# Modulated transformer block: attention and SSM branches, then a gated convolutional FFN

A Trainium2 kernel in Tile, and a series of changes to it. Each change is traced through the code, then its result is given.

The kernel streams weight blocks through a `plan` of `raw` tiles, splits each into a high and a low float32r part on ScalarE and VectorE, and accumulates three products per block in the PSUM tag `mm`. `go()` walks the plan step by step, runs callbacks that `later()` placed in `agenda`, and lets `run_bg` issue pieces of generators for setup, the scan, the q/k preparation and attention. Modulation items mostly sit between weight items; `mod_block` accumulates in the single-slot PSUM tag `m1`, which attention also uses, and `mod_sum` accumulates in an SBUF tile. Large activations share seven slots of the tag `e8`, and `late` and `ffn` pools hold later tiles. `drain()` and `flush()` complete generators and callbacks before their results are used, and the tracked dependencies order the engines.

## The inputs

The reference program's inputs, by name, type and shape:

~~~text
x: float32 [1, 256, 2048]
c: float32 [1, 2048]
positions: int32 [1, 256]
w_mod: float32 [1, 2048, 12288]
b_mod: float32 [1, 12288]
norm1_g: float32 [1, 2048]
w_in: float32 [1, 2048, 8192]
q_norm_g: float32 [1, 128]
k_norm_g: float32 [1, 128]
ssm_lambda_re: float32 [1, 64, 64]
ssm_lambda_im: float32 [1, 64, 64]
ssm_log_dt: float32 [1, 64]
ssm_b_re: float32 [1, 64, 64, 16]
ssm_b_im: float32 [1, 64, 64, 16]
ssm_c_re: float32 [1, 64, 16, 64]
ssm_c_im: float32 [1, 64, 16, 64]
ssm_d: float32 [1, 1024]
w_glu: float32 [1, 1024, 1024]
b_glu: float32 [1, 1024]
w_attn_br: float32 [1, 1024, 2048]
w_ssm_br: float32 [1, 1024, 2048]
w_out: float32 [1, 2048, 2048]
norm2_g: float32 [1, 2048]
w_up: float32 [1, 2048, 11264]
conv_w: float32 [1, 3, 11264]
conv_b: float32 [1, 11264]
w_down: float32 [1, 5632, 2048]
~~~

## The kernel

This version passes the check below. Parts that the changes do not touch are left out, as marked.

~~~python
import math
from contextlib import ExitStack
import numpy as np
import concourse.bass as bass
import concourse.tile as tile
from concourse import mybir
from concourse._compat import with_exitstack
F32 = mybir.dt.float32
F32R = mybir.dt.float32r
I32 = mybir.dt.int32
AF = mybir.ActivationFunctionType
ALU = mybir.AluOpType
AX = mybir.AxisListType
PSUM = bass.MemoryType.PSUM
D = 2048
S = 256
H = 8
DH = 128
HID = 5632
EPS = 1e-6
NEG = -1e30
RND = 12582912.0
def _parts(value, bits, n):
    out = []
    for i in range(n - 1):
        e = math.floor(math.log2(abs(value))) + 1
        q = 2.0 ** (e - bits)
        p = math.floor(value / q) * q
        out.append(p)
        value -= p
    out.append(float(np.float32(value)))
    return out
def constants():
    ident = np.eye(128, dtype=np.float32)
    tri = np.where(np.arange(128)[None, :] <= np.arange(128)[:, None], 0.0, NEG).astype(np.float32)
    mask = np.concatenate([tri, np.zeros((128, 128), np.float32), tri], axis=1)
    par = ((np.arange(128)[:, None] // 64) == ((np.arange(128)[None, :] // 16) % 2)).astype(np.float32)
    half = DH // 2
    inv = (10000.0 ** (-np.arange(half) / half)).astype(np.float32)
    return np.ascontiguousarray(np.concatenate(
        [ident, mask, par, par.T, np.broadcast_to(inv, (128, half))], axis=1))
class Count:
    def __init__(self, engine, price):
        self._engine, self._price, self.time = engine, price, 0.0
    def __getattr__(self, name):
        f = getattr(self._engine, name)
        def call(out, *a, **k):
            self.time += self._price(name, out, a, k)
            return f(out, *a, **k)
        return call
def _free(ap):
    n = 1
    for d in ap.shape[1:]:
        n *= d
    return n
def _dve_price(name, out, a, k):
    src = a[0] if a and hasattr(a[0], "shape") else out
    n = max(_free(out), _free(src))
    fast = name in ("tensor_scalar", "tensor_copy", "memset")
    return 0.065 + n / (1700.0 if fast else 950.0)
def _pe_price(name, out, a, k):
    rhs = a[1]
    n = _free(rhs)
    if name == "transpose":
        return 0.11
    if rhs.dtype == F32R:
        return 0.002 + n * 0.000418
    cols = out.shape[0]
    return (0.002 + n * 0.00167) / (4 if cols == 32 else 1) + 0.01
@with_exitstack
def block_kernel(ctx: ExitStack, tc: tile.TileContext, I, out):
    nc = tc.nc
    V, PE = Count(nc.vector, _dve_price), Count(nc.tensor, _pe_price)
    A, DMA = nc.scalar, nc.sync
    const = ctx.enter_context(tc.tile_pool(name="const", bufs=1))
    wp = ctx.enter_context(tc.tile_pool(name="wp", bufs=1))
    act = ctx.enter_context(tc.tile_pool(name="act", bufs=1))
    sm = ctx.enter_context(tc.tile_pool(name="sm", bufs=2))
    ps = ctx.enter_context(tc.tile_pool(name="ps", bufs=1, space=PSUM))
    def mm_tile(shape, name):
        return ps.tile(shape, F32, name=name, tag="mm", bufs=2)
    def bu_tile(shape, name):
        return ps.tile(shape, F32, name=name, tag="bu", bufs=1)
    def py_tile(shape, name):
        return ps.tile(shape, F32, name=name, tag="py", bufs=1)
    def m1_tile(shape, name):
        return ps.tile(shape, F32, name=name, tag="m1", bufs=1)
    def e8(name, dt=F32, shape=(128, 8, 256)):
        return act.tile(list(shape), dt, name=name, tag="e8", bufs=7)
    def w4(name, shape, dt=F32):
        return sm.tile(list(shape), dt, name=name, tag="w4", bufs=2)
    def wsrc(w, kb, c0):
        return w.rearrange("(k p) n -> p k n", p=128)[:, 2 * kb:2 * kb + 2, c0:c0 + 512]
    RAW = 5
    plan = []
    loaded = []
    place = {"load": 0}
    def load_next():
        kind, src, _ = plan[place["load"]]
        raw = wp.tile([128, 2, 512], F32, name="raw", tag="raw", bufs=RAW)
        DMA.dma_start(raw, src)
        loaded.append(raw)
        place["load"] += 1
    def load_until(i):
        while place["load"] <= i and place["load"] < len(plan):
            load_next()
    bg = []
    agenda = {}
    clock = {"step": 0}
    def later(n, fn):
        agenda.setdefault(clock["step"] + n, []).append(fn)
    def run_bg(force=False):
        V.time = max(V.time, PE.time - 3.0)
        for g in list(bg):
            while V.time < PE.time:
                try:
                    next(g)
                except StopIteration:
                    bg.remove(g)
                    break
    def drain(g):
        for _ in g:
            pass
        if g in bg:
            bg.remove(g)
    hi_lo = {}
    def split_hi(i):
        hi = wp.tile([128, 2, 512], F32R, name="whi", tag="whi", bufs=3)
        A.copy(hi, loaded[i])
        hi_lo[i] = [hi, None]
    def split_lo(i):
        lo = wp.tile([128, 2, 512], F32R, name="wlo", tag="wlo", bufs=3)
        V.tensor_sub(lo, loaded[i], hi_lo[i][0].bitcast(F32))
        hi_lo[i][1] = lo
        loaded[i] = None
    weights = []
    done = {"plan": 0, "hi": 0}
    def add_weights(src, fn):
        weights.append(len(plan))
        plan.append(("w", src, fn))
    def add_mod(src, fn):
        plan.append(("m", src, fn))
    def go():
        while done["plan"] < len(plan):
            i = done["plan"]
            kind, _, fn = plan[i]
            if kind == "m":
                load_until(min(i + RAW - 1, len(plan) - 1))
                fn(loaded[i])
                loaded[i] = None
                done["plan"] += 1
                continue
            n = weights.index(i, max(0, done["hi"] - 4))
            while done["hi"] <= n + 2 and done["hi"] < len(weights):
                load_until(weights[done["hi"]])
                split_hi(weights[done["hi"]])
                split_lo(weights[done["hi"]])
                done["hi"] += 1
            load_until(min(i + RAW - 1, len(plan) - 1))
            fn(*hi_lo.pop(i))
            for f in agenda.pop(clock["step"], []):
                f()
            run_bg()
            clock["step"] += 1
            done["plan"] += 1
    def flush():
        while agenda:
            clock["step"] = min(agenda)
            for f in agenda.pop(clock["step"]):
                f()
    def chan_block(name, w, c0, kbs, act_hi, act_lo, post, k0=0, w0=None):
        st = {}
        def step(u, hi, lo):
            if u == 0:
                st["p"] = mm_tile([128, 4, 256], name)
            p = st["p"]
            for m in range(4):
                ms = slice(128 * m, 128 * m + 128)
                for k in range(2):
                    kk = k0 + 2 * u + k
                    first = u == 0 and k == 0
                    PE.matmul(p[:, m], hi[:, k, ms], act_hi(kk), start=first and m % 2 == 0,
                              stop=False, skip_group_check=True)
                    PE.matmul(p[:, m], hi[:, k, ms], act_lo(kk), start=False, stop=False,
                              skip_group_check=True)
                    PE.matmul(p[:, m], lo[:, k, ms], act_hi(kk), start=False,
                              stop=u == kbs - 1 and k == 1, skip_group_check=True)
            if u == kbs - 1:
                later(1, lambda: post(p))
        for u in range(kbs):
            add_weights(wsrc(w, (w0 if w0 is not None else k0 // 2) + u, c0),
                        lambda hi, lo, u=u: step(u, hi, lo))
    def tok_block(name, w, c0, kbs, act_hi, act_lo, post, k0=0):
        st = {}
        def step(u, hi, lo):
            if u == 0:
                st["p"] = mm_tile([128, 2, 512], name)
            p = st["p"]
            for k in range(2):
                kk = k0 + 2 * u + k
                for t in range(2):
                    ts = slice(128 * t, 128 * t + 128)
                    PE.matmul(p[:, t], act_hi(kk)[:, ts], hi[:, k], start=(u == 0 and k == 0), stop=False)
                    PE.matmul(p[:, t], act_hi(kk)[:, ts], lo[:, k], start=False, stop=False)
                    PE.matmul(p[:, t], act_lo(kk)[:, ts], hi[:, k], start=False,
                              stop=(u == kbs - 1 and k == 1))
            if u == kbs - 1:
                later(1, lambda: post(p))
        for u in range(kbs):
            add_weights(wsrc(w, k0 // 2 + u, c0), lambda hi, lo, u=u: step(u, hi, lo))
    cst = const.tile([128, 832], F32, name="cst")
    scr = [e8("scr", shape=(128, 2048)), e8("scr", shape=(128, 2048))]
    used = [0, 0]
    def take(i, n, *shape, dt=F32):
        size = int(np.prod(shape))
        a = scr[i][0:n, used[i]:used[i] + size]
        used[i] += size
        assert used[i] <= 2048
        a = a if dt == F32 else a.bitcast(dt)
        if len(shape) == 2:
            a = a.rearrange("p (a b) -> p a b", b=shape[1])
        if len(shape) == 3:
            a = a.rearrange("p (a b c) -> p a b c", b=shape[1], c=shape[2])
        return a
# ... lines 225 to 241 left out
    ones = const.tile([128, 128], F32, name="ones")
    nc.gpsimd.memset(ones, 1.0)
    cpad = const.tile([128, 16, 32], F32, name="cpad")
    nc.gpsimd.memset(cpad, 0.0)
    vec = const.tile([128, 3, 128], F32, name="vec")
# ... lines 247 to 256 left out
    def rsqrt(y, v, t):
        V.tensor_scalar(y.bitcast(I32), v.bitcast(I32), -0.5, 1597463007.0, op0=ALU.mult, op1=ALU.add)
        for _ in range(3):
            V.scalar_tensor_tensor(t, y, -0.5, y, op0=ALU.mult, op1=ALU.mult)
            V.tensor_mul(t, t, v)
            V.scalar_tensor_tensor(y, t, 1.5, y, op0=ALU.add, op1=ALU.mult)
    two_pi = 2.0 * math.pi
    def reduce_2pi(x, k):
        for period, parts in ((two_pi * 8192.0, _parts(two_pi * 8192.0, 8, 6)),
                              (two_pi, _parts(two_pi, 10, 4)),
                              (two_pi, _parts(two_pi, 10, 4))):
            V.tensor_scalar(k, x, 1.0 / period, RND, op0=ALU.mult, op1=ALU.add)
            V.tensor_scalar(k, k, RND, None, op0=ALU.subtract)
            for c in parts:
                V.scalar_tensor_tensor(x, k, -c, x, op0=ALU.mult, op1=ALU.add)
        V.tensor_scalar(x, x, math.pi, -math.pi, op0=ALU.min, op1=ALU.max)
    def sincos(s, c, x, k):
        V.scalar_tensor_tensor(k, x, -1.0, x, op0=ALU.mult, op1=ALU.max)
        V.tensor_scalar(k, k, -1.0, math.pi / 2, op0=ALU.mult, op1=ALU.add)
        A.activation(s, x, AF.Sin)
        A.activation(c, k, AF.Sin)
    def exp_exact(y, x, k, r, ki):
# ... lines 279 to 281 left out
        l1, l2 = _parts(math.log(2.0), 16, 2)
        V.scalar_tensor_tensor(r, k, -l1, x, op0=ALU.mult, op1=ALU.add)
        V.scalar_tensor_tensor(r, k, -l2, r, op0=ALU.mult, op1=ALU.add)
        V.tensor_scalar(y, r, 1.0 / 40320.0, None, op0=ALU.mult)
        for i in range(7, 0, -1):
            V.scalar_tensor_tensor(y, y, 1.0 / math.factorial(i), r, op0=ALU.add, op1=ALU.mult)
        V.tensor_scalar(y, y, 1.0, None, op0=ALU.add)
        V.tensor_scalar(k, k, 126.0, 0.0, op0=ALU.add, op1=ALU.max)
        V.tensor_scalar(ki, k, 8388608.0, None, op0=ALU.mult)
        V.tensor_mul(y, y, ki.bitcast(F32))
        V.tensor_scalar(y, y, 2.0, None, op0=ALU.mult)
    w_mod = I["w_mod"][0]
    def mod_block(part, j, finish):
        st = {}
        def step(kb, raw):
            if kb == 0:
                st["p"] = m1_tile([128, 512], "modp")
            for k in range(2):
                r0 = 32 * (2 * (kb % 2) + k)
                PE.matmul(st["p"][r0:r0 + 32], cpad[:, 2 * kb + k], raw[:, k], start=kb < 2, stop=kb >= 6,
                          tile_position=(0, r0))
            if kb == 7:
                rows = sm.tile([128, 512], F32, name="rows", tag="rows", bufs=1)
                A.copy(rows, st["p"])
                finish(rows)
        return [(wsrc(w_mod, kb, D * part + 512 * j), lambda raw, kb=kb: step(kb, raw)) for kb in range(8)]
    def cols_of(rows, part, j, dst):
        p = m1_tile([128, 4, 128], "modt")
        for m in range(4):
            PE.transpose(p[:, m], rows[:, 128 * m:128 * m + 128], ident)
        V.tensor_reduce(dst[:, 4 * j:4 * j + 4], p[:, :, 0:128:32], axis=AX.X, op=ALU.add)
        V.tensor_add(dst[:, 4 * j:4 * j + 4], dst[:, 4 * j:4 * j + 4],
                     b_mod[:, 16 * part + 4 * j:16 * part + 4 * j + 4])
    def mod_sum(part, j, dst, acc_tile):
        c0 = D * part + 512 * j
        st = {}
        def step(kb, raw):
            if kb == 0:
                st["a"] = acc_tile()
                nc.gpsimd.memset(st["a"], 0.0)
                nc.gpsimd.dma_start(st["a"][0:1], I["b_mod"][:, c0:c0 + 512])
            for k in range(2):
                V.scalar_tensor_tensor(st["a"], raw[:, k], cpad[:, 2 * kb + k, 0:1], st["a"],
                                       op0=ALU.mult, op1=ALU.add)
            if kb == 7:
                def finish():
                    p = m1_tile([128, 512], "modb")
                    PE.matmul(p, ones, st["a"], start=True, stop=True)
                    A.copy(dst[:, 512 * j:512 * j + 512], p)
                later(2, finish)
        return [(wsrc(w_mod, kb, c0), lambda raw, kb=kb: step(kb, raw)) for kb in range(8)]
    sh1 = const.tile([128, 16], F32, name="sh1")
    a1 = const.tile([128, 16], F32, name="a1")
    sh2 = const.tile([128, 16], F32, name="sh2")
    a2 = const.tile([128, 16], F32, name="a2")
    def scale_cols(dst, g, j):
        s = slice(4 * j, 4 * j + 4)
        V.scalar_tensor_tensor(dst[:, s], dst[:, s], 1.0, g[:, s], op0=ALU.add, op1=ALU.mult)
    ss = sm.tile([128, 2, 2], F32, name="ss", tag="ss")
    v2 = sm.tile([128, 2], F32, name="v2", tag="v2")
    r2 = sm.tile([128, 2], F32, name="r2", tag="r2")
    t2 = sm.tile([128, 2], F32, name="t2", tag="t2")
    xT = []
    def norm1():
        for j in range(2):
            for t in range(2):
                junk = w4("junk", (128, 1024))
                A.activation(junk, x0[j][:, t], AF.Square, accum_out=ss[:, t, j:j + 1])
        V.tensor_add(v2, ss[:, :, 0], ss[:, :, 1])
        V.tensor_scalar(v2, v2, 1.0 / D, EPS, op0=ALU.mult, op1=ALU.add)
        rsqrt(r2, v2, t2)
        for j in range(2):
            for t in range(2):
                V.tensor_scalar(x0[j][:, t], x0[j][:, t], r2[:, t:t + 1], None, op0=ALU.mult)
        for j in range(2):
            xT.append(e8("xT"))
            for q in range(2):
                p = mm_tile([128, 4, 256], "xps")
                for m in range(4):
                    for t in range(2):
                        c0 = 512 * q + 128 * m
                        PE.transpose(p[:, m, 128 * t:128 * t + 128], x0[j][:, t, c0:c0 + 128], ident)
                A.copy(xT[j][:, 4 * q:4 * q + 4], p)
    hT = [act.tile([128, 16, 256], F32R, name="hThi", tag="hThi"),
          act.tile([128, 16, 256], F32R, name="hTlo", tag="hTlo")]
    h_hi = lambda k: hT[0][:, k]
    h_lo = lambda k: hT[1][:, k]
    def make_h(j):
        for k in range(4 * j, 4 * j + 4):
            xk = xT[k // 8][:, k % 8]
            V.tensor_scalar(xk, xk, a1[:, k:k + 1], sh1[:, k:k + 1], op0=ALU.mult, op1=ALU.add)
            A.copy(hT[0][:, k], xk)
            V.tensor_sub(hT[1][:, k], xk, hT[0][:, k].bitcast(F32))
    def mod1(j):
        def sc(rows):
            cols_of(rows, 1, j, a1)
            scale_cols(a1, norm1_g, j)
        def sh(rows):
            cols_of(rows, 0, j, sh1)
            make_h(j)
        return mod_block(1, j, sc) + mod_block(0, j, sh)
    ssm_ctx = ExitStack()
    sp = ssm_ctx.enter_context(tc.tile_pool(name="ssm", bufs=1))
    Z = {}
    def setup():
# ... lines 387 to 391 left out
        P = {n: take(1, 32, 128) for n in ("lr", "li", "mag", "x", "k", "cos", "sin", "t", "cre", "cim", "den")}
# ... lines 393 to 426 left out
        bsrc = [sp.tile([32, 128, 16], F32, name="bsrc", tag="s8", bufs=2) for _ in range(2)]
# ... lines 428 to 445 left out
        pt = sp.tile([128, 5, 32], F32, name="spt")
# ... lines 447 to 450 left out
        for i in range(2):
            ta = const.tile([128, 2, 128], F32, name=f"ta{i}")
            tb = const.tile([128, 2, 128], F32, name=f"tb{i}")
# ... lines 454 to 463 left out
        def square():
            t0, t1 = tw[0][:, :, 0], tw[1][:, :, 0]
            V.tensor_mul(t0, pw[:, 0], pw[:, 0])
            V.tensor_mul(t1, pw[:, 1], pw[:, 1])
            V.scalar_tensor_tensor(pw[:, 1], pw[:, 0], 2.0, pw[:, 1], op0=ALU.mult, op1=ALU.mult)
            V.tensor_sub(pw[:, 0], t0, t1)
# ... lines 470 to 486 left out
        for n in ("rc", "rs", "ns", "gc", "gs", "d0", "d16"):
            Z[n] = sp.tile([128, 32, 16], F32, name="z_" + n)
# ... lines 489 to 512 left out
        bx2 = sp.tile([128, 2, 32, 2, 16], F32, name="bx", tag="s8", bufs=2)
        for i in range(2):
# ... lines 515 to 525 left out
            dst = sp.tile([128, 8, 128], F32, name=f"z_b{i}")
# ... lines 527 to 534 left out
        for i, n in enumerate(("ssm_c_re", "ssm_c_im")):
# ... lines 536 to 541 left out
            dst = sp.tile([128, 8, 128], F32, name=f"z_c{i}")
# ... lines 543 to 552 left out
        Z["conv_w"] = const.tile([128, 3, 88], F32, name="conv_w")
        V.tensor_copy(Z["conv_w"], p[:, :, 0:88])
        yield 0
    def ssm_scan(u):
        s1 = sp.tile([128, 2, 2, 2, 256], F32, name="s1", tag="s8", bufs=2)
        s2 = sp.tile([128, 2, 2, 2, 256], F32, name="s2", tag="s8", bufs=2)
        w, z, q, x = s1[:, 0], s1[:, 1], s2[:, 0], s2[:, 1]
        st = {}
        def enter(n):
            ct, b = divmod(n, 2)
            st["bu"] = bu_tile([128, 2, 2, 256], "bu")
            for t in range(2):
                r0 = 64 * b + 32 * t
                for i in range(2):
                    PE.matmul(st["bu"][:, t, i], Z["b"][i][r0:r0 + 32, ct], u[r0:r0 + 32, ct],
                              start=True, stop=True, tile_position=(r0, 0))
        def leave(n):
            ct, b = divmod(n, 2)
            if b == 0:
                st["py"] = py_tile([128, 256], "py")
            py = st["py"]
            for j, (cn, a) in enumerate((("cre", lambda t: z[:, t, 0]), ("cre", lambda t: q[:, t, 1]),
                                         ("cim", lambda t: q[:, t, 0]), ("cim", lambda t: z[:, t, 1]))):
                for t in range(2):
                    r0 = 64 * b + 32 * t
                    PE.matmul(py[r0:r0 + 32], Z[cn][:, ct, r0:r0 + 32], a(t), start=j == 0, stop=j == 3,
                              tile_position=(0, r0))
        def finish(n):
            ct, b = divmod(n, 2)
            if b == 1:
                V.scalar_tensor_tensor(u[:, ct], u[:, ct], ssm_d[:, ct:ct + 1], st["py"],
                                       op0=ALU.mult, op1=ALU.add)
                A.activation(u[:, ct], u[:, ct], AF.Gelu_apprx_tanh)
        enter(0)
        yield 1
        for n in range(16):
            tt = slice(2 * n, 2 * n + 2)
            bu = st["bu"]
            dec = sp.tile([128, 2, 512], F32, name="dec", tag="dec", bufs=1)
# ... lines 592 to 612 left out
            f1, f2, f3 = (sp.tile([128, 2, 2, 16], F32, name="f" + k, tag="f" + k, bufs=1) for k in "123")
# ... lines 614 to 644 left out
    rq = sm.tile([128, 2, 8], F32, name="rq", tag="rq", bufs=1)
    def qk_finish(raw, i, dst):
        ta, tb = Z["tab", i]
        s16 = sm.tile([128, 2, 8], F32, name="s16", tag="s16", bufs=1)
        r16 = rq if i == 0 else sm.tile([128, 2, 8], F32, name="r16", tag="r16", bufs=1)
        t16 = sm.tile([128, 2, 8], F32, name="t16", tag="t16", bufs=1)
        r4 = raw.rearrange("p t (h d) -> p t h d", d=128)
        junk = w4("junk", (128, 128))
        for t in range(2):
            for h in range(8):
                A.activation(junk, r4[:, t, h], AF.Square, accum_out=s16[:, t, h:h + 1])
        yield 1
        V.tensor_scalar(s16, s16, 1.0 / DH, EPS, op0=ALU.mult, op1=ALU.add)
        rsqrt(r16, s16, t16)
        if i == 0:
            V.tensor_scalar(rq, rq, DH ** -0.5, None, op0=ALU.mult)
        yield 0
        lo, hi = slice(0, 64), slice(64, 128)
        for b in range(2):
            hs = slice(4 * b, 4 * b + 4)
            qb = w4("qb", (128, 2, 4, 128))
            bt = lambda a, s: a[:, :, None, s].to_broadcast([128, 2, 4, s.stop - s.start])
            V.tensor_mul(qb[:, :, :, lo], r4[:, :, hs, hi], bt(tb, lo))
            V.tensor_mul(qb[:, :, :, hi], r4[:, :, hs, lo], bt(tb, hi))
            yield 0
            V.tensor_mul(r4[:, :, hs], r4[:, :, hs], bt(ta, slice(0, 128)))
            V.tensor_add(r4[:, :, hs], r4[:, :, hs], qb)
            if i == 1:
                for t in range(2):
                    for h in range(4 * b, 4 * b + 4):
                        A.activation(r4[:, t, h], r4[:, t, h], AF.Copy, scale=r16[:, t, h:h + 1])
            yield 1
            for c in range(2):
                pt = m1_tile([128, 2, 256], "qt")
                for h in range(2):
                    for t in range(2):
                        PE.transpose(pt[:, h, 128 * t:128 * t + 128], r4[:, t, 4 * b + 2 * c + h], ident)
                A.copy(dst[:, 4 * b + 2 * c:4 * b + 2 * c + 2], pt)
                yield 1
    def attention(qT, kT, v, y):
        cut = (slice(0, 128), slice(128, 384))
        for h in range(H):
            sc = m1_tile([128, 384], "sc")
            PE.matmul(sc[:, 0:128], qT[:, h, 0:128], kT[:, h, 0:128], start=True, stop=True)
            PE.matmul(sc[:, 128:384], qT[:, h, 128:256], kT[:, h], start=True, stop=True)
            yield 1
            e = w4("e", (128, 384))
            V.tensor_add(e, sc, mask)
            mx = sm.tile([128, 2], F32, name="mx", tag="mx")
            l = sm.tile([128, 2], F32, name="l", tag="l")
            for t in range(2):
                V.tensor_reduce(mx[:, t:t + 1], e[:, cut[t]], axis=AX.X, op=ALU.max)
            V.scalar_tensor_tensor(mx, mx, -1.0, rq[:, :, h], op0=ALU.mult, op1=ALU.mult)
            for t in range(2):
                A.activation(e[:, cut[t]], e[:, cut[t]], AF.Exp, bias=mx[:, t:t + 1],
                             scale=rq[:, t, h:h + 1], accum_out=l[:, t:t + 1])
            yield 1
            V.reciprocal(l, l)
            for t in range(2):
                V.tensor_scalar(e[:, cut[t]], e[:, cut[t]], l[:, t:t + 1], None, op0=ALU.mult)
            yield 1
            pt = m1_tile([128, 384], "pt")
            for i in range(3):
                PE.transpose(pt[:, 128 * i:128 * i + 128], e[:, 128 * i:128 * i + 128], ident)
            et = w4("et", (128, 384))
            A.copy(et, pt)
            yield 1
            po = m1_tile([128, 256], "po")
            hs = slice(128 * h, 128 * h + 128)
            PE.matmul(po, v[:, 0, hs], et[:, 0:256], start=True, stop=False)
            PE.matmul(po[:, 128:256], v[:, 1, hs], et[:, 256:384], start=False, stop=True)
            A.copy(y[:, h], po)
            yield 1
    m0 = mod1(0)
    for src, fn in m0[0:8]:
        add_mod(src, fn)
    go()
    norm1()
    for src, fn in m0[8:16]:
        add_mod(src, fn)
    go()
    set_gen = setup()
    bg.append(set_gen)
    w_in = I["w_in"][0]
    accs = {}
    def gather(key, b, c, p):
        if c == 0 and b == 0:
            accs[key] = e8(key, shape=(128, 2048))
        flat = p.rearrange("p a b -> p (a b)")
        if key == "u":
            dst = accs[key][:, 1024 * b:1024 * b + 1024]
        else:
            dst = accs[key].rearrange("p (t n) -> p t n", t=2)[:, :, 512 * b:512 * b + 512]
            flat = p
        if c == 0:
            A.copy(dst, flat)
        else:
            V.tensor_add(dst, dst, flat)
        if c == 3 and b == 1:
            finished(key)
    gens = {}
    def finished(key):
        if key == "u":
            uT = accs["u"].rearrange("p (c n) -> p c n", c=8)
            gens["uT"] = uT
            gens["scan"] = ssm_scan(uT)
            bg.append(gens["scan"])
        if key == "k":
            gens["kT"] = e8("kT")
            gens["kf"] = qk_finish(accs["k"].rearrange("p (t n) -> p t n", t=2), 1, gens["kT"])
            bg.insert(0, gens["kf"])
        if key == "q":
            drain(gens["kf"])
            gens["qT"] = e8("qT")
            gens["qf"] = qk_finish(accs["q"].rearrange("p (t n) -> p t n", t=2), 0, gens["qT"])
            bg.insert(0, gens["qf"])
        if key == "v":
            def attn():
                yield from gens["qf"]
                y = e8("ya")
                yield from attention(gens["qT"], gens["kT"], accs["v"].rearrange("p (t n) -> p t n", t=2), y)
                gens["ya"] = [e8("ya_hi", F32R), e8("ya_lo", F32R)]
                A.copy(gens["ya"][0], y)
                V.tensor_sub(gens["ya"][1], y, gens["ya"][0].bitcast(F32))
            if gens["qf"] in bg:
                bg.remove(gens["qf"])
            gens["attn"] = attn()
            bg.insert(0, gens["attn"])
    cols = {"u": 3072, "k": 1024, "q": 0, "v": 2048}
    for c in range(4):
        nxt = mod1(c + 1) if c < 3 else []
        n_slots, m = 16, 0
        if c == 3:
            drain(set_gen)
        slot = 0
        for key in ("u", "k", "q", "v"):
            for b in range(2):
                block = chan_block if key == "u" else tok_block
                before = len(plan)
                block(key + "p", w_in, cols[key] + 512 * b, 2, h_hi, h_lo,
                      lambda p, key=key, b=b, c=c: gather(key, b, c, p), k0=4 * c)
                if nxt:
                    take_w = plan[before:]
                    del plan[before:]
                    del weights[-2:]
                    for item in take_w:
                        slot += 1
                        weights.append(len(plan))
                        plan.append(item)
                        while m < min(16, math.ceil(16 * slot / 14)):
                            add_mod(*nxt[m])
                            m += 1
        go()
    sig_s = [None, None]
    mA = [None, None]
    def sig_post(b, p):
        if b % 2 == 0:
            sig_s[b // 2] = e8("sig_s")
        A.activation(sig_s[b // 2][:, 4 * (b % 2):4 * (b % 2) + 4], p, AF.Sigmoid)
    mods = []
    for j in range(4):
        def sc(rows, j=j):
            cols_of(rows, 4, j, a2)
            scale_cols(a2, norm2_g, j)
        mods += mod_block(4, j, sc)
        mods += mod_block(3, j, lambda rows, j=j: cols_of(rows, 3, j, sh2))
    def with_mods(add, n):
        before, wb = len(plan), len(weights)
        add()
        items = plan[before:]
        del plan[before:]
        del weights[wb:]
        for item in items:
            weights.append(len(plan))
            plan.append(item)
            place["mod"] = place.get("mod", 0.0) + n
            while place["mod"] >= 1.0:
                place["mod"] -= 1.0
                if mods:
                    add_mod(*mods.pop(0))
    w_a, w_s, w_glu = I["w_attn_br"][0], I["w_ssm_br"][0], I["w_glu"][0]
    st_g = {}
    def ga_post(b, p):
        st_g[b] = w4("sga", (128, 4, 256))
        A.activation(st_g[b], p, AF.Sigmoid)
    def pa_post(b, p):
        if b % 2 == 0:
            mA[b // 2] = e8("mA")
        V.tensor_mul(mA[b // 2][:, 4 * (b % 2):4 * (b % 2) + 4], st_g.pop(b), p)
    for b in range(4):
        chan_block("gsp", w_in, 6144 + 512 * b, 8, h_hi, h_lo, lambda p, b=b: sig_post(b, p))
    go()
    chan_block("gap", w_in, 4096, 8, h_hi, h_lo, lambda p: ga_post(0, p))
    go()
    drain(gens["attn"])
    ya = gens["ya"]
    for b in range(4):
        def both():
            if b:
                chan_block("gap", w_in, 4096 + 512 * b, 8, h_hi, h_lo, lambda p, b=b: ga_post(b, p))
            chan_block("pap", w_a, 512 * b, 4, lambda k: ya[0][:, k], lambda k: ya[1][:, k],
                       lambda p, b=b: pa_post(b, p))
        with_mods(both, 1.6)
        go()
    flush()
    for src, fn in mods:
        add_mod(src, fn)
    go()
    drain(gens["scan"])
    ssm_ctx.close()
    late_ctx = ExitStack()
    late = late_ctx.enter_context(tc.tile_pool(name="late", bufs=1))
    def l8(name, dt=F32, shape=(128, 8, 256)):
        return late.tile(list(shape), dt, name=name, tag="l8", bufs=4)
    yh, yl, ysh, ysl = (l8(n, F32R) for n in ("yh", "yl", "ysh", "ysl"))
    g1b = late.tile([128, 2048], F32, name="g1b")
    uT = gens["uT"]
    for ct in range(8):
        A.copy(yh[:, ct], uT[:, ct])
        V.tensor_sub(yl[:, ct], uT[:, ct], yh[:, ct].bitcast(F32))
    def glu_post(b, p):
        sg4 = w4("sg", (128, 4, 256))
        for m in range(4):
            ct = 4 * b + m
            sg = sg4[:, m]
            A.activation(sg, p[:, m], AF.Sigmoid, bias=b_glu[:, ct:ct + 1])
            V.tensor_mul(sg, sg, uT[:, ct])
            A.copy(ysh[:, ct], sg)
            V.tensor_sub(ysl[:, ct], sg, ysh[:, ct].bitcast(F32))
    mods = []
    for j in range(4):
        mods += mod_sum(2, j, g1b, lambda: late.tile([128, 512], F32, name="acc", tag="acc", bufs=2))
    mh, ml = [None, None], [None, None]
    def pp_post(b, p):
        if b % 2 == 0:
            mh[b // 2], ml[b // 2] = e8("mh", F32R), e8("ml", F32R)
        ms = slice(4 * (b % 2), 4 * (b % 2) + 4)
        t = w4("mt", (128, 4, 256))
        V.tensor_mul(t, p, sig_s[b // 2][:, ms])
        V.tensor_add(t, t, mA[b // 2][:, ms])
        A.copy(mh[b // 2][:, ms], t)
        V.tensor_sub(ml[b // 2][:, ms], t, mh[b // 2][:, ms].bitcast(F32))
    for b in range(2):
        with_mods(lambda: chan_block("glup", w_glu, 512 * b, 4, lambda k: yh[:, k], lambda k: yl[:, k],
                                     lambda p, b=b: glu_post(b, p)), 0.6)
    for b in range(4):
        with_mods(lambda: chan_block("ppp", w_s, 512 * b, 4, lambda k: ysh[:, k], lambda k: ysl[:, k],
                                     lambda p, b=b: pp_post(b, p)), 0.6)
    go()
    x2, xT2 = [], []
    ssq = sm.tile([128, 2, 4], F32, name="ssq", tag="ssq")
    def x2c(c0, n):
        return x2[c0 // 1024][:, :, c0 % 1024:c0 % 1024 + n]
    def load_x():
        for i in range(2):
            x2.append(e8("x2", shape=(128, 2, 1024)))
            nc.gpsimd.dma_start(x2[i], xsrc[:, :, 1024 * i:1024 * i + 1024])
            xT2.append(l8("xT2"))
    def out_post(b, p):
        cs = slice(512 * b, 512 * b + 512)
        tmp = w4("otmp", (128, 2, 512))
        for t in range(2):
            xt = x2c(512 * b, 512)[:, t]
            V.tensor_mul(tmp[:, t], p[:, t], g1b[:, cs])
            V.tensor_add(xt, xt, tmp[:, t])
            A.activation(tmp[:, t], xt, AF.Square, accum_out=ssq[:, t, b:b + 1])
        def turn():
            for c in range(2):
                pt = bu_tile([128, 2, 256], "x2p") if c else py_tile([128, 2, 256], "x2p")
                for m in range(2):
                    for t in range(2):
                        c0 = 512 * b + 256 * c + 128 * m
                        PE.transpose(pt[:, m, 128 * t:128 * t + 128], x2c(c0, 128)[:, t], ident)
                for m in range(2):
                    k = 4 * b + 2 * c + m
                    A.activation(xT2[k // 8][:, k % 8], pt[:, m], AF.Copy, scale=a2[:, k:k + 1])
        later(2, turn)
    for b in range(4):
        with_mods(lambda: tok_block("outp", I["w_out"][0], 512 * b, 8, lambda k: mh[k // 8][:, k % 8],
                                    lambda k: ml[k // 8][:, k % 8], lambda p, b=b: out_post(b, p)), 0.75)
        if b == 0:
            later(2, load_x)
        go()
    flush()
    late_ctx.close()
    v2 = sm.tile([128, 2], F32, name="v2", tag="v2")
    r2 = sm.tile([128, 2], F32, name="r2", tag="r2")
    t2 = sm.tile([128, 2], F32, name="t2", tag="t2")
    V.tensor_reduce(v2, ssq, axis=AX.X, op=ALU.add)
    V.tensor_scalar(v2, v2, 1.0 / D, EPS, op0=ALU.mult, op1=ALU.add)
    rsqrt(r2, v2, t2)
    pr = m1_tile([128, 256], "pr")
    dg = w4("dg", (128, 2, 128))
    for t in range(2):
        V.tensor_scalar(dg[:, t], ident, r2[:, t:t + 1], None, op0=ALU.mult)
        PE.matmul(pr[:, 128 * t:128 * t + 128], ones, dg[:, t], start=True, stop=True)
    rb = w4("rb", (128, 256))
    V.tensor_copy(rb, pr)
    h2 = [act.tile([128, 16, 256], F32R, name="h2hi", tag="hThi"),
          act.tile([128, 16, 256], F32R, name="h2lo", tag="hTlo")]
    h2_hi = lambda k: h2[0][:, k]
    h2_lo = lambda k: h2[1][:, k]
    for k in range(16):
        xk = xT2[k // 8][:, k % 8]
        V.tensor_mul(xk, xk, rb)
        A.activation(h2[0][:, k], xk, AF.Identity, bias=sh2[:, k:k + 1])
        V.scalar_tensor_tensor(h2[1][:, k], xk, sh2[:, k:k + 1], h2[0][:, k].bitcast(F32),
                               op0=ALU.add, op1=ALU.subtract)
    ffn = ctx.enter_context(tc.tile_pool(name="ffn", bufs=1))
    w_up, w_down = I["w_up"][0], I["w_down"][0]
    g2b = ffn.tile([128, 2048], F32, name="g2b")
    mods = []
    for j in range(4):
        mods += mod_sum(5, j, g2b, lambda: ffn.tile([128, 512], F32, name="acc", tag="acc", bufs=2))
    conv_w = Z["conv_w"]
    def conv(p, dst, m, ct):
        A.activation(dst, p[:, m], AF.Identity, bias=conv_b[:, ct:ct + 1], scale=conv_w[:, 2, ct:ct + 1])
        V.scalar_tensor_tensor(dst[:, 1:256], p[:, m, 0:255], conv_w[:, 1, ct:ct + 1], dst[:, 1:256],
                               op0=ALU.mult, op1=ALU.add)
        V.scalar_tensor_tensor(dst[:, 2:256], p[:, m, 0:254], conv_w[:, 0, ct:ct + 1], dst[:, 2:256],
                               op0=ALU.mult, op1=ALU.add)
    gates, gx = {}, {}
    def gate_post(j, p):
        gates[j] = ffn.tile([128, 4, 256], F32, name="gate", tag="gate", bufs=2)
        for m in range(4):
            conv(p, gates[j][:, m], m, 44 + 4 * j + m)
            A.activation(gates[j][:, m], gates[j][:, m], AF.Silu)
    def val_post(j, n, p):
        val = ffn.tile([128, 4, 256], F32, name="val", tag="val", bufs=1)
        if n < 5:
            gx[j] = e8("g", F32R, (128, 2, 4, 256))
        else:
            gx[j] = ffn.tile([128, 2, 4, 256], F32R, name="g", tag="g", bufs=1)
        for m in range(4):
            conv(p, val[:, m], m, 4 * j + m)
            V.tensor_mul(val[:, m], val[:, m], gates[j][:, m])
            A.copy(gx[j][:, 0, m], val[:, m])
            V.tensor_sub(gx[j][:, 1, m], val[:, m], gx[j][:, 0, m].bitcast(F32))
    def down_post(hf, b, p):
        cs = slice(512 * b, 512 * b + 512)
        tmp = w4("dtmp", (128, 2, 512))
        V.tensor_mul(tmp, p, g2b[:, None, cs].to_broadcast([128, 2, 512]))
        V.tensor_add(x2c(512 * b, 512), x2c(512 * b, 512), tmp)
        if hf == 1:
            DMA.dma_start(out.rearrange("o (t p) n -> p (o t) n", p=128)[:, :, cs], x2c(512 * b, 512))
# ... lines 990 to 1001 left out
_INS = ['x', 'c', 'positions', 'w_mod', 'b_mod', 'norm1_g', 'w_in', 'q_norm_g', 'k_norm_g',
# ... lines 1003 to 1005 left out
def kernel(**inputs):
# ... lines 1007 to 1012 left out
    for name, a in given.items():
        arrays[f"in_{name}_dram"] = a
        aps[name] = nc.dram_tensor(f"in_{name}_dram", a.shape, mybir.dt.from_np(a.dtype),
                                   kind="ExternalInput").ap()
    out = nc.dram_tensor("out_0_dram", (1, S, D), F32, kind="ExternalOutput").ap()
# ... lines 1018 to 1022 left out
~~~

## The check

Each version is built for the chip and then run in the instruction-level simulator with its race detector on. The run must end, and the outputs must be finite and agree with the reference within bounds. A version can fail by a data race (a PSUM bank conflict among them), a semaphore race, a deadlock, NaN or inf, wrong values, a read of memory that it has not written, or a refusal by the build. The simulator fills memory that was never written with NaN and refuses most reads of bytes that still belong to an earlier tile. Tile gives a tile its slot at its first write; tiles of one tag take their slots in the order in which the code first writes them, while other ready work may be reordered; a deadlock over slots is found when the kernel is built.

## Change 1, to the kernel above

~~~diff
--- before.py
+++ after.py
@@ -764,8 +764,11 @@
                 y = e8("ya")
                 yield from attention(gens["qT"], gens["kT"], accs["v"].rearrange("p (t n) -> p t n", t=2), y)
                 gens["ya"] = [e8("ya_hi", F32R), e8("ya_lo", F32R)]
-                A.copy(gens["ya"][0], y)
-                V.tensor_sub(gens["ya"][1], y, gens["ya"][0].bitcast(F32))
+                for h in range(0, H, 2):
+                    hs = slice(h, h + 2)
+                    A.copy(gens["ya"][0][:, hs], y[:, hs])
+                    V.tensor_sub(gens["ya"][1][:, hs], y[:, hs], gens["ya"][0][:, hs].bitcast(F32))
+                    yield 0
             if gens["qf"] in bg:
                 bg.remove(gens["qf"])
             gens["attn"] = attn()
~~~

The single copy and subtraction that fill ya_hi and ya_lo at the end of attn() become four pairs of two heads each, with a yield 0 after every pair. Two things are to be checked: whether all four pairs are issued before the pap blocks read gens["ya"], and whether the e8 tag has slots for ya_hi and ya_lo while y stays held across the yields.

The `pap` blocks read the two tiles through `lambda k: ya[0][:, k]` and `lambda k: ya[1][:, k]`, with `ya = gens["ya"]` assigned after `drain(gens["attn"])`. `drain` runs `for _ in g` to the generator's end. The ranges `slice(0, 2)` to `slice(6, 8)` cover all H = 8 heads, and no instruction follows the last `yield 0`. Every pair that `run_bg` left over is therefore issued before `both()` adds a `pap` block.

`e8` has seven slots. `drain(gens["kf"])` issues the readers of k before `qT` exists, and `yield from gens["qf"]` issues those of q before `y`. What can be held then is uT, v, kT, qT, ya and two `sig_s`: seven. The last reads of v, kT and qT are issued inside `attention`, ahead of the first pair, so three slots come free for `ya_hi` and `ya_lo`.

Across the yields uT, ya, ya_hi, ya_lo and two `sig_s` make six. `mA` is first written in `pa_post`, after the drain, when the last read of `y` is already issued; uT, ya_hi, ya_lo, two `sig_s` and two `mA` make seven.

Verdict: it passes the check.

Result: the version passed the check.

## Change 2, to the kernel above

~~~diff
--- before.py
+++ after.py
@@ -134,7 +134,7 @@
         hi_lo[i][1] = lo
         loaded[i] = None
     weights = []
-    done = {"plan": 0, "hi": 0}
+    done = {"plan": 0, "hi": 0, "lo": 0}
     def add_weights(src, fn):
         weights.append(len(plan))
         plan.append(("w", src, fn))
@@ -150,7 +150,7 @@
                 loaded[i] = None
                 done["plan"] += 1
                 continue
-            n = weights.index(i, max(0, done["hi"] - 4))
+            n = weights.index(i, max(0, done["lo"] - 4))
             while done["hi"] <= n + 2 and done["hi"] < len(weights):
                 load_until(weights[done["hi"]])
                 split_hi(weights[done["hi"]])
@@ -164,9 +164,9 @@
             clock["step"] += 1
             done["plan"] += 1
     def flush():
-        while agenda:
-            clock["step"] = min(agenda)
-            for f in agenda.pop(clock["step"]):
+        for k in sorted(agenda):
+            clock["step"] = k
+            for f in agenda.pop(k):
                 f()
     def chan_block(name, w, c0, kbs, act_hi, act_lo, post, k0=0, w0=None):
         st = {}
@@ -318,15 +318,18 @@
         def step(kb, raw):
             if kb == 0:
                 st["a"] = acc_tile()
-                nc.gpsimd.memset(st["a"], 0.0)
-                nc.gpsimd.dma_start(st["a"][0:1], I["b_mod"][:, c0:c0 + 512])
+                V.tensor_scalar(st["a"], raw[:, 0], cpad[:, 0, 0:1], None, op0=ALU.mult)
             for k in range(2):
-                V.scalar_tensor_tensor(st["a"], raw[:, k], cpad[:, 2 * kb + k, 0:1], st["a"],
-                                       op0=ALU.mult, op1=ALU.add)
+                if kb or k:
+                    V.scalar_tensor_tensor(st["a"], raw[:, k], cpad[:, 2 * kb + k, 0:1], st["a"],
+                                           op0=ALU.mult, op1=ALU.add)
             if kb == 7:
+                brow = sm.tile([1, 512], F32, name="brow", tag="rows", bufs=1)
+                nc.gpsimd.dma_start(brow, I["b_mod"][:, c0:c0 + 512])
                 def finish():
                     p = m1_tile([128, 512], "modb")
-                    PE.matmul(p, ones, st["a"], start=True, stop=True)
+                    PE.matmul(p, ones, st["a"], start=True, stop=False)
+                    PE.matmul(p, ones[0:1, :], brow, start=False, stop=True)
                     A.copy(dst[:, 512 * j:512 * j + 512], p)
                 later(2, finish)
         return [(wsrc(w_mod, kb, c0), lambda raw, kb=kb: step(kb, raw)) for kb in range(8)]
@@ -681,7 +684,7 @@
                         PE.transpose(pt[:, h, 128 * t:128 * t + 128], r4[:, t, 4 * b + 2 * c + h], ident)
                 A.copy(dst[:, 4 * b + 2 * c:4 * b + 2 * c + 2], pt)
                 yield 1
-    def attention(qT, kT, v, y):
+    def attention(qT, kT, v, y_hi, y_lo):
         cut = (slice(0, 128), slice(128, 384))
         for h in range(H):
             sc = m1_tile([128, 384], "sc")
@@ -713,8 +716,9 @@
             hs = slice(128 * h, 128 * h + 128)
             PE.matmul(po, v[:, 0, hs], et[:, 0:256], start=True, stop=False)
             PE.matmul(po[:, 128:256], v[:, 1, hs], et[:, 256:384], start=False, stop=True)
-            A.copy(y[:, h], po)
+            A.copy(y_hi[:, h], po)
             yield 1
+            V.tensor_sub(y_lo[:, h], po, y_hi[:, h].bitcast(F32))
     m0 = mod1(0)
     for src, fn in m0[0:8]:
         add_mod(src, fn)
@@ -761,11 +765,9 @@
         if key == "v":
             def attn():
                 yield from gens["qf"]
-                y = e8("ya")
-                yield from attention(gens["qT"], gens["kT"], accs["v"].rearrange("p (t n) -> p t n", t=2), y)
                 gens["ya"] = [e8("ya_hi", F32R), e8("ya_lo", F32R)]
-                A.copy(gens["ya"][0], y)
-                V.tensor_sub(gens["ya"][1], y, gens["ya"][0].bitcast(F32))
+                yield from attention(gens["qT"], gens["kT"], accs["v"].rearrange("p (t n) -> p t n", t=2),
+                                     *gens["ya"])
             if gens["qf"] in bg:
                 bg.remove(gens["qf"])
             gens["attn"] = attn()
@@ -903,11 +905,11 @@
     def out_post(b, p):
         cs = slice(512 * b, 512 * b + 512)
         tmp = w4("otmp", (128, 2, 512))
+        V.tensor_mul(tmp, p, g1b[:, None, cs].to_broadcast([128, 2, 512]))
+        V.tensor_add(x2c(512 * b, 512), x2c(512 * b, 512), tmp)
         for t in range(2):
-            xt = x2c(512 * b, 512)[:, t]
-            V.tensor_mul(tmp[:, t], p[:, t], g1b[:, cs])
-            V.tensor_add(xt, xt, tmp[:, t])
-            A.activation(tmp[:, t], xt, AF.Square, accum_out=ssq[:, t, b:b + 1])
+            junk = w4("junk2", (128, 512))
+            A.activation(junk, x2c(512 * b, 512)[:, t], AF.Square, accum_out=ssq[:, t, b:b + 1])
         def turn():
             for c in range(2):
                 pt = bu_tile([128, 2, 256], "x2p") if c else py_tile([128, 2, 256], "x2p")
@@ -915,9 +917,8 @@
                     for t in range(2):
                         c0 = 512 * b + 256 * c + 128 * m
                         PE.transpose(pt[:, m, 128 * t:128 * t + 128], x2c(c0, 128)[:, t], ident)
-                for m in range(2):
-                    k = 4 * b + 2 * c + m
-                    A.activation(xT2[k // 8][:, k % 8], pt[:, m], AF.Copy, scale=a2[:, k:k + 1])
+                k = 4 * (b % 2) + 2 * c
+                A.copy(xT2[b // 2][:, k:k + 2], pt)
         later(2, turn)
     for b in range(4):
         with_mods(lambda: tok_block("outp", I["w_out"][0], 512 * b, 8, lambda k: mh[k // 8][:, k % 8],
~~~

The change edits go()'s index start, flush(), mod_sum's bias, attention's direct write of ya_hi and ya_lo, and out_post with its turn(). Two things are to be checked: whether flush() runs every callback, including a turn() that out_post schedules during it, before xT2 is read, and whether h2 still carries the factor a2 once turn() uses a plain A.copy.

Let s be the step of the fourth `outp` block's last weights. There `later(1, lambda: post(p))` files `out_post(3, p)` under s+1, and `go()` ends without running it. The `turn` for b == 2 ran at s-5, and the 32 `mod_sum` items end with the third block (24 x 0.6 + 24 x 0.75 = 32.4), so the agenda holds only s+1. `for k in sorted(agenda):` builds its list once. Running s+1 makes `later(2, turn)` file the last `turn` under s+3, which that list lacks, and `flush()` returns.

That `turn` alone writes k = 4 and 6 of `xT2[1]`, that is `xT2[1][:, 4:8]`. The h2 loop is the next to read `xT2`, and at k = 12 `V.tensor_mul(xk, xk, rb)` reads `xT2[1][:, 4]`. The tile lies in one of four `l8` slots that `yh`, `yl`, `ysh` and `ysl` had filled, so the bytes still belong to an earlier tile and the read is refused.

At the second place `A.copy` drops `scale=a2[:, k:k + 1]`, and the h2 loop applies only `rb` and `sh2`. That fault shows only in finished outputs, so the refused read is met first.

Verdict: it reads memory that it has not written, or goes out of bounds.

Result: the version read memory that it had not written, or went out of bounds.

~~~text
RuntimeError: Attempt to read data for sbuf tensor xT2_7082 (id: 882) accessed memory that's potentially conflicting with
  - yh_6132 (line 860, id: 756)
~~~

## Change 3, to the kernel above

~~~diff
--- before.py
+++ after.py
@@ -822,6 +822,15 @@
                 place["mod"] -= 1.0
                 if mods:
                     add_mod(*mods.pop(0))
+    for b in range(2):
+        chan_block("gsp", w_in, 6144 + 512 * b, 8, h_hi, h_lo, lambda p, b=b: sig_post(b, p))
+    go()
+    drain(gens["attn"])
+    ya = gens["ya"]
+    for b in range(2, 4):
+        with_mods(lambda: chan_block("gsp", w_in, 6144 + 512 * b, 8, h_hi, h_lo,
+                                     lambda p, b=b: sig_post(b, p)), 1)
+        go()
     w_a, w_s, w_glu = I["w_attn_br"][0], I["w_ssm_br"][0], I["w_glu"][0]
     st_g = {}
     def ga_post(b, p):
~~~

Four gsp blocks, a drain of gens["attn"] after the second, and mods interleaved with the last two are inserted ahead of the existing gsp loop, which stays. Two things are to be checked: whether the e8 tag has slots for every sig_s tile beside uT and the attention tiles, and whether the earlier mod_block steps keep their m1 accumulation apart from attention's m1 tiles.

`e8` has seven slots. The first inserted step runs the pending v post, so `finished("v")` creates `gens["attn"]` before its drain. While attention is open only the b == 0 post opens a `sig_s`: uT, v, kT, qT, ya and it make six. `ya_hi` and `ya_lo` follow the last reads of v, kT and qT. After that come at most uT, ya_hi, ya_lo and four `sig_s` tiles: seven. The inserted pair is written and then replaced in the list by the old loop's identical values, so its slots are free for the two `mA` tiles.

`m1` has one slot. `drain(gens["attn"])` issues every `sc`, `pt` and `po` with its reader before `with_mods` adds a mod. At rate 1, sixteen weight items carry sixteen mods: `mod_block(4, 0, ...)` and `mod_block(3, 0, ...)`. `A.copy(rows, st["p"])` precedes `modt`, whose `V.tensor_reduce` precedes the next `modp`. `start=kb < 2` opens each 32-partition quadrant once, and the Trainium skill's page "PSUM — Partial Sum Buffer" states that groups in different quadrants are independent. The remaining 48 mods fit the later 40 x 1.6 = 64 places.

Verdict: it passes the check.

Result: the version passed the check.

## Change 4, to the kernel above

~~~diff
--- before.py
+++ after.py
@@ -903,11 +903,11 @@
     def out_post(b, p):
         cs = slice(512 * b, 512 * b + 512)
         tmp = w4("otmp", (128, 2, 512))
+        V.tensor_mul(tmp, p, g1b[:, None, cs].to_broadcast([128, 2, 512]))
+        V.tensor_add(x2c(512 * b, 512), x2c(512 * b, 512), tmp)
         for t in range(2):
-            xt = x2c(512 * b, 512)[:, t]
-            V.tensor_mul(tmp[:, t], p[:, t], g1b[:, cs])
-            V.tensor_add(xt, xt, tmp[:, t])
-            A.activation(tmp[:, t], xt, AF.Square, accum_out=ssq[:, t, b:b + 1])
+            junk = w4("junk2", (128, 512))
+            A.activation(junk, x2c(512 * b, 512)[:, t], AF.Square, accum_out=ssq[:, t, b:b + 1])
         def turn():
             for c in range(2):
                 pt = bu_tile([128, 2, 256], "x2p") if c else py_tile([128, 2, 256], "x2p")
@@ -915,9 +915,8 @@
                     for t in range(2):
                         c0 = 512 * b + 256 * c + 128 * m
                         PE.transpose(pt[:, m, 128 * t:128 * t + 128], x2c(c0, 128)[:, t], ident)
-                for m in range(2):
-                    k = 4 * b + 2 * c + m
-                    A.activation(xT2[k // 8][:, k % 8], pt[:, m], AF.Copy, scale=a2[:, k:k + 1])
+                k = 4 * (b % 2) + 2 * c
+                A.copy(xT2[b // 2][:, k:k + 2], pt)
         later(2, turn)
     for b in range(4):
         with_mods(lambda: tok_block("outp", I["w_out"][0], 512 * b, 8, lambda k: mh[k // 8][:, k % 8],
~~~

out_post now multiplies and adds both token halves in one instruction each and squares into separate junk2 tiles, and turn() evacuates each pt with one A.copy. Two things are to be checked: whether the two w4 slots serve tmp and both junk2 tiles without a circular wait, and whether xT2 or a later step still applies a2 before h2 is formed.

`w4` has two slots. `tmp` is written by `V.tensor_mul` and last read by `V.tensor_add(x2c(512 * b, 512), x2c(512 * b, 512), tmp)`, both issued ahead of either `junk2`. Each `junk2` is written by one `A.activation` and read by nothing; only its `accum_out` in `ssq` is used. Three tiles pass through two slots, and each waits only on instructions issued before it, so no circle forms.

In `turn()`, `k = 4 * (b % 2) + 2 * c` gives 0 and 2, or 4 and 6, so with `xT2[b // 2]` all sixteen column groups are written. They hold the bare transpose of x2. The h2 loop then runs `V.tensor_mul(xk, xk, rb)`, where `rb` carries only `r2`, and `A.activation(h2[0][:, k], xk, AF.Identity, bias=sh2[:, k:k + 1])`; the low part adds `sh2` again.

`scale_cols(a2, norm2_g, j)` put (scale + 1) times the norm gain into `a2`, and the removed `scale=a2[:, k:k + 1]` was where it entered. The lines from `turn()` to h2 multiply by nothing else, so h2 is x2·r2 + sh2 without its per-channel factor, and the FFN computes on wrong input.

Verdict: it gives wrong values.

Result: the version gave wrong values.

~~~text
output 0 (1, 256, 2048): relative error 9.802e-01 (under 2e-2 is asked for); farthest at (0, 79, 1169): -1.705100417137146 for -188.2891845703125
~~~
